# A change to a kernel

A Trainium2 kernel in raw Bass. Each change is traced through the code before it is run; then its result is given, and at the end why.

## The inputs

From the reference program:

~~~python
D_MODEL = 2048
BATCH = 1
SEQ = 128
DEPTH = 1
DEC_BATCH = 1
DEC_SEQ = 512
PAST_LEN = 128
GRID_W = 64
D_RNN = 1024
RNN_BLOCKS = 8
RNN_BS = D_RNN // RNN_BLOCKS
CONV_W = 4
CONV_LEFT = 2
LRU_C = 8.0
N_HEADS = 8
HD = 64
VD = 2 * HD
QK_W = N_HEADS * 2 * HD
ATT_W = N_HEADS * VD
Q_BLOCK = 128
ROPE_BASE = 10000.0
ROPE_AXIS_DIM = HD // 2
N_EXPERTS = 16
D_EXPERT = 1024
EC_FACTOR = 2
EPS = 1e-6
IN_COLS = 2 * D_RNN + 2 * QK_W + ATT_W + 2 * D_MODEL
SPLITS = (D_RNN, 2 * D_RNN, 2 * D_RNN + QK_W, 2 * D_RNN + 2 * QK_W, 2 * D_RNN + 2 * QK_W + ATT_W)
kernel_name = 'hybrid_diffusion_rglru_diffattn_ec'
~~~

The reference program's inputs, by name, type and shape:

~~~text
x_prompt: float32 [1, 128, 2048]
x_sample: float32 [1, 512, 2048]
cache_k: float32 [1, 1, 128, 8, 128]
cache_v: float32 [1, 1, 128, 8, 128]
state_rnn: float32 [1, 1, 2, 1024]
c: float32 [1, 2048]
c_ctx: float32 [2048]
w_mod: float32 [1, 2048, 12288]
b_mod: float32 [1, 12288]
g_pre1: float32 [1, 2048]
g_post1: float32 [1, 2048]
g_pre2: float32 [1, 2048]
g_post2: float32 [1, 2048]
w_in: float32 [1, 2048, 9216]
conv_w: float32 [1, 4, 1024]
conv_b: float32 [1, 1024]
lru_wr: float32 [1, 2, 8, 128, 128]
lru_br: float32 [1, 2, 1024]
lru_wi: float32 [1, 2, 8, 128, 128]
lru_bi: float32 [1, 2, 1024]
lru_lam: float32 [1, 2, 1024]
lam_q1: float32 [1, 64]
lam_k1: float32 [1, 64]
lam_q2: float32 [1, 64]
lam_k2: float32 [1, 64]
g_sub: float32 [1, 128]
w_a_out: float32 [1, 1024, 2048]
w_b_out: float32 [1, 1024, 2048]
w_o: float32 [1, 2048, 2048]
w_router: float32 [1, 2048, 16]
w_e_gate: float32 [1, 16, 2048, 1024]
w_e_up: float32 [1, 16, 2048, 1024]
w_e_down: float32 [1, 16, 1024, 2048]
~~~

## The kernel

This version passes the check below. Parts that the changes do not touch are left out, as marked.

~~~python
from contextlib import ExitStack
import numpy as np
import concourse.bass as bass
from concourse import mybir
F32 = mybir.dt.float32
F32R = mybir.dt.float32r
U32 = mybir.dt.uint32
ALU = mybir.AluOpType
ACT = mybir.ActivationFunctionType
AX = mybir.AxisListType
P = 128
D = 2048
N_LAT, N_CTX = 512, 128
N_TOK = N_LAT + N_CTX
TT = N_TOK // P
HALF = N_TOK // 2
KT = D // P
# ... lines 18 to 30 left out
V_COL, GATE_COL = 4096, 5120
NRAW = 4
NHL = 2
# ... lines 34 to 37 left out
QUADS = [8, 2, 8, 8, 4, 8, NE * 6]
Q_MOD, Q_V, Q_IN, Q_GATE, Q_AB, Q_O, Q_EXP = (sum(QUADS[:i]) for i in range(7))
CW, CB, BR, BI, LAM_, H0, NEG = 0, 4, 5, 7, 9, 11, 13
NPRM = 15
N_PAR = 13
PER_HEAD = 44
# ... lines 44 to 53 stand in the diff
    row, col = (pos // GRID_W).astype(np.float32), (pos % GRID_W).astype(np.float32)
    axis = HD // 2
    inv = (np.float32(10000.0) ** (-np.arange(0, axis, 2, dtype=np.float32) / np.float32(axis))).astype(np.float32)
    ang = np.concatenate([row[:, None] * inv, col[:, None] * inv], axis=-1).astype(np.float32)
# ... lines 58 to 60 left out
class Own:
# ... lines 62 to 70 left out
    def leave(self, count):
        assert self.n - self.start == self.per, (self.n - self.start, self.per)
        self.n, self.off = self.start + count * self.per, 0
def trunk(nc, a, out_ctx, out_lat, out_k, out_v, out_state):
    ctx = ExitStack()
    with ctx:
# ... lines 77 to 90 left out
        UB = D * 4
        raw_at = area(NRAW * UB)
        raw = at("raw", [P, NRAW, D], F32, raw_at)
        split_at = area(NHL * UB)
        w_hi = at("w_hi", [P, NHL, D], F32R, split_at)
        w_lo = at("w_lo", [P, NHL, D], F32R, area(NHL * UB))
        ra, rb = area(KT * N_TOK * 4), area(KT * N_TOK * 4)
        hi = at("hi", [P, KT, N_TOK], F32R, ra)
        lo = at("lo", [P, KT, N_TOK], F32R, rb)
# ... lines 100 to 107 left out
        s0 = top["at"]
        s_end = nc.sbuf_usable_end
        PLACED = {}
        def place(at0, items):
            o, made = at0, {}
            for name, shape, dt in items:
                made[name] = at(name, shape, dt, o)
                PLACED[name] = o
                o += -(-int(np.prod(shape[1:])) * 4 // 64) * 64
            assert o <= s_end, (o, s_end)
            return made
# ... lines 119 to 125 stand in the diff
                       ("lamp", [1, 2, 64], F32), ("lams", [1, 8], F32), ("ones_row", [1, P], F32),
                       ("sp_a", [P, 16], F32), ("sp_b", [P, 16], F32), ("sp_c", [P, 16], F32),
                       ("sp_d", [P, 16], F32), ("A1", [P, 2, KT], F32), ("ones2", [P, 4], F32)])
# ... lines 129 to 132 left out
        c_hl = at("c_hl", [P, KT, 4], F32R, mod_at + 2 * UB)
        A["diag"] = at("diag", [P, 2, P], F32, mod_at + 2 * UB + 256)
        mod_acc = at("mod_acc", [P, 2, D], F32, s0 + 15360)
        acc_hi = at("acc_hi", [P, 2, D], F32R, mod_at)
        acc_lo = [at("acc_lo0", [P, D], F32R, mod_at + 2 * UB), at("acc_lo1", [P, D], F32R, s0)]
        m_row2 = at("m_row2", [2, D], F32, s0)
        assert s0 + 15360 + 2 * UB <= PLACED["rows1"] and mod_at + NMOD * UB <= s_end
        v_stage = at("v_stage", [P, TT, 512], F32, s0)
        stage = at("stage", [P, 2, N_TOK], F32, s0 + TT * 512 * 4)
        C = place(s0, [("rope", [P, 2, N_LAT], F32), ("k_turn", [P, N_LAT], F32), ("q_turn", [P, N_LAT], F32),
# ... lines 143 to 207 left out
        ps = ctx.enter_context(nc.psum_tensor("ps", [P, 8, 512], F32))
# ... lines 209 to 215 left out
        raw_loaded = [sem(f"raw_loaded{i}") for i in range(2 * NRAW)]
        mod_loaded = [sem(f"mod_loaded{i}") for i in range(NMOD)]
        hi_ready = sem("hi_ready")
        lo_ready = sem("lo_ready")
        halves_used = sem("halves_used")
# ... lines 221 to 223 left out
        S = {n: sem(n) for n in (
            "const_set", "c_loaded", "rows_turned", "cols_ready", "c_act", "c_ready", "small_dve", "small_act",
            "lam_val", "lam_spread",
            "sqrt_x", "xn_ready", "x_turned", "xt_act", "xt_dve", "b_loaded", "m_row_ready", "m_stored",
            "zero_stored", "row_act", "mod_used", "mod_hi", "mod_lo", "mod_summed", "rows3_turned", "a1_ready", "tok_hi", "tok_lo",
            "bank_done", "bank_taken", "v_stored", "in_a_done", "in_taken", "in_stored",
# ... lines 230 to 255 left out
        CREDIT = {"mod_used": KT, "m_row_ready": 1, "bank_taken": TT, "v_free": 1, "in_taken": 2, "stage_free": 2,
                  "gate_taken": 2, "g_stage_free": 2, "k_new_free": 1, "o_ready": 1, "o_n_free": 1, "pdT_taken": 1,
                  "mix_done": 2, "ye_ready": 4, "ye_free": 1}
        def give(eng, *names):
            for n in names:
                eng.sem_inc(S[n], CREDIT[n])
        def wait(eng, name, value):
            eng.wait_ge(S[name], value + (LATER[name][1] if name in LATER else CREDIT.get(name, 0)))
        def used(n):
            return 2 * n + 2 * NHL
        def half_of(p):
            return slice(p * 1024, (p + 1) * 1024)
        def split_hi(act, quad, j, fine=False):
            quad, j = quad + j // NRAW, j % NRAW
            u = quad * NRAW + j
            act.wait_ge(raw_loaded[j], (quad + 1) * INC)
            for p in range(2 if fine else 1):
                act.wait_ge(halves_used, 2 * u + (p + 1 if fine else 2))
                s = half_of(p) if fine else slice(0, D)
                act.activation(w_hi[:, j % NHL, s], raw[:, j, s], ACT.Copy).then_inc(hi_ready, 1 if fine else 2)
        def split_lo(dve, quad, j, fine=False):
            quad, j = quad + j // NRAW, j % NRAW
            u = quad * NRAW + j
            for p in range(2 if fine else 1):
                dve.wait_ge(hi_ready, 2 * u + (p + 1 if fine else 2))
                s = half_of(p) if fine else slice(0, D)
                dve.tensor_tensor(w_lo[:, j % NHL, s], raw[:, j, s], w_hi[:, j % NHL, s].bitcast(F32),
                                  ALU.subtract).then_inc(lo_ready, 1 if fine else 2)
# ... lines 284 to 290 left out
        def exp_split_hi(act, e, k):
            first = isinstance(e, int) and e == 0 and k < NEH
            act.wait_ge(raw_loaded[k % NSLOT], exp_loads(e, k))
            act.wait_ge(halves_used, used(Q_EXP * NRAW) if first else 2 * exp_unit(e, k))
            act.activation(we_hi[:, k % NEH, :], raw_slot(k), ACT.Copy).then_inc(hi_ready, 2)
        def exp_split_lo(dve, e, k):
            dve.wait_ge(hi_ready, 2 * exp_unit(e, k) + 2)
            TTn = dve.tensor_tensor
            TTn(we_lo[:, k % NEH, :], raw_slot(k), we_hi[:, k % NEH, :].bitcast(F32), ALU.subtract
                ).then_inc(lo_ready, 2)
        def unit_wait(pe, quad, j):
            pe.wait_ge(lo_ready, 2 * NRAW + 2 * (quad * NRAW + j + 1))
        def mod_w(m):
            return ((w_hi[:, 0, :], w_lo[:, 0, :]), (w_hi[:, 1, :], w_lo[:, 1, :]), (w3_hi[:], w3_lo[:]))[m % 3]
        def tile_hi(act, m):
            act.wait_ge(raw_loaded[m % NRAW], (m // NRAW + 1) * INC)
            for p in range(2):
                if 2 * m + p > 1:
                    act.wait_ge(halves_used, 2 * m + p - 1)
                act.activation(mod_w(m)[0][:, half_of(p)], raw[:, m % NRAW, half_of(p)], ACT.Copy).then_inc(hi_ready, 1)
        def tile_lo(dve, m):
            for p in range(2):
                dve.wait_ge(hi_ready, 2 * m + p + 1)
                dve.tensor_tensor(mod_w(m)[1][:, half_of(p)], raw[:, m % NRAW, half_of(p)],
                                  mod_w(m)[0][:, half_of(p)].bitcast(F32), ALU.subtract).then_inc(lo_ready, 1)
# ... lines 316 to 323 left out
        def change(eng, k, drained=True):
            if drained:
                eng.drain().then_inc(phase, 1)
            else:
                eng.sem_inc(phase, 1)
# ... lines 329 to 331 left out
        def o_bank_wait(eng, ps_, c, i):
            n = (3, 2)[ps_]
            if i < n - 1:
                eng.wait_ge(S["bank_done"], 2 * (TT - 1) + (2 * c if ps_ == 0 else 8 + c) + i + 1)
            else:
                eng.wait_ge(halves_used, used((Q_O + 4 * ps_ + c + 1) * 4))
# ... lines 338 to 341 left out
        def three(pe, out, s_hi, s_lo, m_hi, m_lo, start, stop):
            pe.matmul(out, s_lo, m_hi, start=start, stop=False)
            pe.matmul(out, s_hi, m_lo, start=False, stop=False)
            return pe.matmul(out, s_hi, m_hi, start=False, stop=stop)
        def leave(pe):
            pe.drain().then_inc(phase, 1)
        block = ctx.enter_context(nc.Block())
        @block.sync
        def _(sp):
            def load(quad, j, parts):
                sp.wait_ge(lo_ready, 2 * (quad * NRAW + j + 1))
# ... lines 353 to 363 stand in the diff
                         w[(4 * kq + 2 * i) * P:(4 * kq + 2 * i + 2) * P, bass.ds(c0, 512)].rearrange(
                             "(k p) n -> p k n", p=P)) for i in range(2)]
            def tall(pieces, j, c0):
# ... lines 367 to 375 stand in the diff
                    if k >= NMOD:
                        wait(sp, "mod_used", g * KT + k + 1 - NMOD)
                    else:
                        wait(sp, "mod_used", g * KT)
                        if g:
                            sp.wait_ge(S["mod_summed"], g)
                    sp.dma_start(mod_raw[:, k % NMOD, :], w_mod[k * P:(k + 1) * P, (g + 2) * D:(g + 3) * D]
                                 ).then_inc(mod_loaded[k % NMOD], 16)
            for j in range(4):
                load(Q_IN, j, tall(w_in2, j, j * P))
            for u in range(32):
                mod_tiles(u // 8, u % 8)
                c0 = (u + 4) * P if u < 28 else GATE_COL + (u - 28) * P
                load(Q_IN + u // 4 + 1, u % 4, tall(w_in2, u % 4, c0))
            with sp.Fori(1, 8) as i:
                for j in range(4):
                    load(Q_GATE + i, j, tall(w_in2, j, GATE_COL + (i * 4 + j) * P))
            def w_ab(i, js=range(4)):
                for j in js:
                    load(Q_AB + i, j, tall([a["w_a_out"][0], a["w_b_out"][0]], j, (i * 4 + j) * P))
            w_ab(0, (0, 1))
            zs = d_z.rearrange("(k p) n -> p k n", p=P)
            for i in range(2):
                sp.wait_ge(lo_ready, 2 * (Q_AB * NRAW + 2 + i + 1))
                sp.wait_ge(S["y_stored"], 3 * (i + 1) * 16)
                sp.dma_start(raw[:, 2 + i, 0:3 * N_TOK].rearrange("p (k n) -> p k n", k=3), zs[:, 3 * i:3 * i + 3, :]
                             ).then_inc(S[f"z_loaded{i}"], 16)
            sp.wait_ge(halves_used, used(Q_AB * 4))
            for i, ks in ((1, slice(6, NB)), (0, slice(NB, KT - 1))):
                sp.wait_ge(S[f"z_loaded{i}"], 16)
                sp.wait_ge(*((S["y_stored"], NB * 16) if i else (S["o_stored"], (NH - 1) * 16)))
                sp.dma_start(zT[:, ks, :], zs[:, ks, :]).then_inc(S[f"z_loaded{i}"], 16)
            for i in range(2):
                sp.wait_ge(S["split_in_lo"], 3 * (i + 1))
# ... lines 410 to 418 left out
            sp.wait_ge(phase, 4 * 4)
            for i, v in enumerate((2, 3)):
                sp.dma_start(VL[:, i, :], row(d_vec[v:v + 1, :])).then_inc(S["vec_lat_loaded"], 16)
# ... lines 422 to 435 left out
            def expert(e):
                for k in range(UNITS):
                    u, first = exp_unit(e, k), isinstance(e, int) and k < NSLOT
                    if not first:
                        sp.wait_ge(lo_ready, 2 * u - 6)
                    elif k < NRAW:
                        sp.wait_ge(lo_ready, 2 * u + 2)
                    elif k == 4:
                        sp.wait_ge(halves_used, used(Q_EXP * 4))
                    elif k == 6:
                        sp.wait_ge(S["o_taken"], 20)
                    elif k == 7:
                        sp.wait_ge(S["h2_stored1"], 2 * 16)
# ... lines 449 to 453 left out
                    sp.dma_start(raw_slot(k), src).then_inc(raw_loaded[k % NSLOT], 16)
# ... lines 455 to 457 left out
            for v in range(2):
                sp.wait_ge(lo_ready, 2 * NRAW + 2 * (exp_unit(NE - 1, KT + v) + 1))
                sp.dma_start(G2[:, v, :], row(d_vec[4 + v:5 + v, :])).then_inc(S["g2_loaded"], 16)
        @block.gpsimd
        def _(pool):
            give(pool, "v_free", "stage_free", "g_stage_free", "k_new_free", "o_n_free", "ye_free")
            def plain():
                pool.sem_inc(S["passed"], 1)
            def stored(done, value, free):
                pool.wait_ge(S[done], value)
                pool.sem_inc(S[free], 1)
# ... lines 469 to 481 left out
            loads += [(A["lamv"][0:1, i, :], a[n]) for i, n in enumerate(("lam_q1", "lam_q2", "lam_k1", "lam_k2"))]
# ... lines 483 to 487 left out
            leave(pool)
            for c in range(2):
                wait(pool, "bank_taken", TT * (c + 1))
# ... lines 491 to 493 left out
                pool.dma_start(d_v[:, bass.ds(c * 512, 512)].rearrange("(t p) n -> p t n", p=P), v_stage[:]
                               ).then_inc(S["v_stored"], 16)
                pool.dma_start(heads(out_v[0, 0])[:, bass.ds(c * 512, 512)], v_stage[:, TT - 1, :]
                               ).then_inc(S["v_stored"], 16)
                stored("v_stored", c * 32 + 32, "v_free")
            for u in range(32):
                wait(pool, "in_taken", 2 * (u + 1))
                pool.dma_start(d_proj[u * P:(u + 1) * P, :], stage[:, u % 2, :]).then_inc(S["in_stored"], 16)
                stored("in_stored", (u + 1) * 16, "stage_free")
                if u % 8 == 7:
                    g = u // 8
# ... lines 505 to 511 stand in the diff
            def load_head(h):
                pool.dma_start(C["xr"][:], d_proj[bass.ds(h * P, P), :]).then_inc(S["xr_loaded"], 16)
                for i, w in enumerate(("lru_wr", "lru_wi")):
                    pool.dma_start(C["lru_w"][:, i::2, :], a[w][0].rearrange("d b i j -> (b i) d j")[bass.ds(h * P, P)]
                                   ).then_inc(S["lruw_loaded"], 16)
                turns = (("k", "k_turn", 24, "k_loaded"), ("q_in", "q_turn", 16, "q_loaded"))
                for name, _, n, ready in turns:
                    pool.dma_start(C[name][:], d_proj[bass.ds((h + n) * P, P), :]).then_inc(S[ready], 16)
                pool.dma_start(C["k_past"][:], heads(a["cache_k"][0, 0])[:, bass.ds(h * P, P)]
# ... lines 521 to 523 left out
                for _, turned, n, ready in turns:
                    for r in range(0, P, HD // 2):
                        pool.dma_start(C[turned][r:r + HD // 2, :],
                                       d_proj[bass.ds((h + n) * P + (r ^ (HD // 2)), HD // 2), 0:N_LAT]).then_inc(S[ready], 16)
                pool.dma_start(C["gr"][:], d_proj[bass.ds((h + 8) * P, P), :]).then_inc(S["gr_loaded"], 16)
            def load_values(h):
                pool.dma_start(C["v"][:, 0, :], heads(a["cache_v"][0, 0])[:, bass.ds(h * P, P)]
                               ).then_inc(S["v_loaded"], 16)
                pool.dma_start(C["v"][:, 1:TT + 1, :], d_v[:, bass.ds(h * P, P)].rearrange("(t p) n -> p t n", p=P)
                               ).then_inc(S["v_loaded"], 16)
            def head(h, last):
                def store_gate(j):
                    wait(pool, "gate_taken", 2 * (h * 4 + j) + 2)
                    plain()
                    pool.dma_start(d_proj[bass.ds((h * 4 + 40 + j) * P, P), :], C["g_stage"][:, j % 2, :]
# ... lines 539 to 548 left out
                pool.dma_start(d_z[bass.ds(h * P, P), :], L["li0"][:]).then_inc(S["y_stored"], 16)
# ... lines 550 to 558 left out
                if not last:
                    wait(pool, "o_ready", 2 * h + 2)
                    plain()
                    pool.dma_start(d_z[bass.ds((h + 8) * P, P), :], C["o_n"][:]).then_inc(S["o_stored"], 16)
# ... lines 563 to 593 left out
            pool.wait_ge(halves_used, used((Q_O + 4) * 4))
# ... lines 595 to 630 left out
        def _(act):
# ... lines 632 to 642 left out
            act.activation(c_hl[:, :, 0:2], A["sc"][:].rearrange("p (v k) -> p k v", v=2), ACT.Copy).then_inc(S["c_act"], 1)
            tile_hi(act, 0)
            def square(t):
                act.wait_ge(x_loaded[t % 2], (t // 2 + 1) * 16)
                own.settle()
                own.done(act.activation(A["junk0"][:], x_in[:, t, :], ACT.Square, accum_out=stats[:, t:t + 1]))
                own.settle()
                act.activation(stats[:, 8 + t:9 + t], stats[:, t:t + 1], ACT.Sqrt, bias=eps_col, scale=1.0 / D
                               ).then_inc(S["sqrt_x"], 1)
            def take_x(t):
                for kq in (0, 2):
                    act.wait_ge(S["x_turned"], 4 * t + kq + 1)
                    act.activation(xT[:, 4 * kq:4 * kq + 4, t * P:(t + 1) * P],
                                   ps[:, 4 + kq, :].rearrange("p (k n) -> p k n", k=4), ACT.Copy
                                   ).then_inc(S["xt_act"], 1)
            def tokens(k):
                for v, s in ((0, slice(0, N_LAT)), (1, slice(N_LAT, N_TOK))):
                    own.done(act.activation(xT[:, k, s], xT[:, k, s], ACT.Identity, scale=A["A1"][:, v, k:k + 1],
# ... lines 661 to 693 stand in the diff
            act.activation(A["sp_b"][:], A["sp_a"][:], ACT.Exp, scale=-1.0).then_inc(S["small_act"], 1)
            for kq in range(4):
                split_hi(act, Q_V + 1, kq + 1)
            for u in range(32):
                split_hi(act, Q_IN + u // 4, u % 4 + 1)
                act.wait_ge(S["in_a_done"], u + 1)
                wait(act, "stage_free", u - 1)
                act.activation(stage[:, u % 2, 0:HALF], ps[:, 5, 0:HALF], ACT.Copy).then_inc(S["in_taken"], 1)
                act.wait_ge(halves_used, used(u + Q_IN * 4 + 1))
                act.activation(stage[:, u % 2, HALF:N_TOK], ps[:, 6, 0:HALF], ACT.Copy).then_inc(S["in_taken"], 1)
                if u % 8 == 6:
                    wait(act, "mod_used", (u // 8 + 1) * KT)
                    act.activation(acc_hi[:], mod_acc[:], ACT.Copy).then_inc(S["mod_hi"], 1)
            change(act, 2)
            att = C["att"]
            def branch(k):
                brings = {0: (S["z_loaded0"], 16), 3: (S["z_loaded1"], 16), 6: (S["z_loaded1"], 32), NB: (S["z_loaded0"], 32)}
                if k == 0:
                    act.wait_ge(halves_used, used(Q_AB * 4))
# ... lines 713 to 716 left out
                act.activation(hi[:, k, :], z_tile(k), ACT.Copy).then_inc(S["split_in_hi"], 1)
            def ab_second_hi(p):
                act.wait_ge(raw_loaded[1], (Q_AB + 1) * INC)
                act.wait_ge(halves_used, used(Q_AB * 4))
                act.activation(w_hi[:, 1, half_of(p)], raw[:, 1, half_of(p)], ACT.Copy).then_inc(hi_ready, 1)
            def head(h, final):
                def take(j, half):
# ... lines 724 to 726 left out
                    else:
                        act.wait_ge(halves_used, used(h * 4 + Q_GATE * 4 + j + 1))
                    act.activation(C["g_stage"][:, j % 2, half * HALF:(half + 1) * HALF], ps[:, 5 + half, 0:HALF],
                                   ACT.Copy).then_inc(S["gate_taken"], 1)
# ... lines 731 to 759 left out
                def take_T(qt):
# ... lines 761 to 768 left out
                    else:
                        act.activation(C["pT_ctx"][:], ps[:, 4, 0:P], ACT.Copy).then_inc(S["pdT_taken"], 1)
# ... lines 771 to 836 left out
            def mixed_hi(x, kq, cols):
                for k in range(4 * kq, 4 * kq + 4):
                    if x is hiA and (k == 0 or k >= KT - 2):
                        wait(act, "mix_done", max(k + 1, KT - 2))
                    act.activation(x[:, k, :], mix[:, k, cols], ACT.Copy).then_inc(S["split_in_hi"], 1)
            act.wait_ge(halves_used, used((Q_AB + 4) * 4))
# ... lines 843 to 858 left out
            def square(q):
                t = ORDER[q]
                act.wait_ge(S["x2_ready"], q + 1)
                if q >= 2:
                    act.wait_ge(S[f"h2_stored{q % 2}"], q // 2 * 16)
                own.done(act.activation(h2[:, q % 2, :], t_out[:, t, :], ACT.Square, accum_out=stats[:, 48 + t:49 + t]))
                own.settle()
                act.activation(stats[:, 48 + t:49 + t], stats[:, 48 + t:49 + t], ACT.Sqrt, bias=eps_col, scale=1.0 / D
                               ).then_inc(S["x2_sqrt"], 1)
# ... lines 868 to 917 left out
            def take_xs(e, par):
                b = 4 * par
                act.wait_ge(S["xsT_done"], 2 * e + 1)
                act.activation(xs_hi[:, 0:12, :].rearrange("p (b k) n -> p b (k n)", b=2), ps[:, b + 1:b + 3, 0:6 * CAP],
                               ACT.Copy).then_inc(S["xs_hi_done"], 1)
                act.wait_ge(S["xsT_done"], 2 * e + 2)
                act.activation(xs_hi[:, 12:16, :].rearrange("p k n -> p (k n)"), ps[:, b + 3, 0:4 * CAP],
                               ACT.Copy).then_inc(S["xs_hi_done"], 1)
            def expert(e, par, last):
                a_, b_ = 4 * par, 4 - 4 * par
                for k in range(NEH, UNITS + (0 if last else NEH)):
# ... lines 929 to 932 left out
                    if k == 10:
                        act.wait_ge(halves_used, used(exp_unit(e, 8)))
                        act.activation(E["hid"][0:CAP, :].rearrange("p (b n) -> p b n", b=2), ps[0:CAP, a_:a_ + 2, :],
                                       ACT.Silu).then_inc(S["silu_done"], 1)
                    if k == 17:
                        for h in range(2):
                            act.wait_ge(S["hidT_done"], 2 * e + h + 1)
                            act.activation(hid_hi[:, 4 * h:4 * h + 4, :].rearrange("p k n -> p (k n)"),
                                           ps[:, (a_, b_)[h], 0:4 * CAP], ACT.Copy).then_inc(S["hidT_hi"], 1)
                    if k == 19 and not last:
                        take_xs(e + 1, 1 - par)
                act.wait_ge(halves_used, used(exp_unit(e, UNITS)))
# ... lines 945 to 974 left out
        def _(dve):
            give(dve, "m_row_ready", "bank_taken", "o_ready", "mix_done", "ye_ready")
            dve.sem_inc(lo_ready, 2 * NRAW)
# ... lines 978 to 990 left out
            TTn(c_hl[:, :, 2:4], A["sc"][:].rearrange("p (v k) -> p k v", v=2), c_hl[:, :, 0:2].bitcast(F32), ALU.subtract
                ).then_inc(S["c_ready"], 1)
            tile_lo(dve, 0)
            def norm_diagonal(t):
                dve.wait_ge(S["sqrt_x"], t + 1)
                own.done(dve.reciprocal(stats[:, 16 + t:17 + t], stats[:, 8 + t:9 + t]))
                own.settle()
                TS(A["diag"][:, t % 2, :], ident[:], stats[:, 16 + t:17 + t], None, ALU.mult).then_inc(S["xn_ready"], 1)
            def take_x(t):
                for kq in (1, 3):
# ... lines 1001 to 1009 stand in the diff
                own.settle()
                own.done(TTn(dst, r[:, 2:4, :], dst, ALU.add))
                if g:
                    own.settle()
                    STT(A["A1"][:, :, 8 * h:8 * h + 8], dst, 1.0, A["cols_b"][:, None, 8 * h:8 * h + 8].to_broadcast([P, 2, 8]),
                        ALU.add, ALU.mult).then_inc(S["a1_ready"], 1)
# ... lines 1016 to 1048 stand in the diff
                for t in range(TT):
                    if t < TT - 1:
                        dve.wait_ge(S["bank_done"], c * (TT - 1) + t + 1)
# ... lines 1052 to 1061 stand in the diff
            dve.tensor_reduce(A["lams"][0:1, 0:2], A["lamp"][:], AX.X, ALU.add).then_inc(S["small_dve"], 1)
            dve.wait_ge(S["small_act"], 1)
            own.done(TTn(A["lams"][0:1, 4:5], A["lams"][0:1, 2:3], A["lams"][0:1, 3:4], ALU.subtract))
            own.settle()
# ... lines 1066 to 1089 left out
                                     A["cols2"][:, 0:104].rearrange("p (m b) -> p m b", b=NB)))
            own.settle()
            sdv = sd.rearrange("p (m b) -> p m b", b=NB)
# ... lines 1093 to 1099 stand in the diff
            own.done(dve.tensor_copy(lam_col, ps[:, 7, 0:1]))
            take_values(1)
            def mod_tile(g, k):
                slot = k % NMOD
                per_group = (KT - slot + NMOD - 1) // NMOD
                dve.wait_ge(mod_loaded[slot], 16 * (g * per_group + k // NMOD + 1))
                if k:
                    own.settle()
                for v in range(2):
                    w, c = mod_raw[:, slot, :], A["sc"][:, v * KT + k:v * KT + k + 1]
                    if k == 0:
                        last = TS(mod_acc[:, v, :], w, c, None, ALU.mult)
                    else:
                        last = STT(mod_acc[:, v, :], w, c, mod_acc[:, v, :], ALU.mult, ALU.add)
                    if v == 0:
                        own.done(last)
                own.settle()
                last.then_inc(S["mod_used"], 1)
                wait(dve, "mod_used", g * KT + k + 1)
# ... lines 1119 to 1127 left out
            def mod_row2(g):
                dve.wait_ge(S["b_loaded"], (g + 1) * 16)
                m = m_row2[:].rearrange("p (b n) -> p b n", b=4)
                TTn(m, ps[0:2, 0:4, :], m, ALU.add).then_inc(S["m_row_ready"], 1)
# ... lines 1132 to 1174 left out
            def branch(k):
                dve.wait_ge(S["split_in_hi"], k + 1)
                TTn(lo[:, k, :], z_tile(k), hi[:, k, :].bitcast(F32), ALU.subtract).then_inc(S["split_in_lo"], 1)
            def ab_second_lo(p):
                dve.wait_ge(hi_ready, 2 * (Q_AB * NRAW + 1) + p + 1)
                TTn(w_lo[:, 1, half_of(p)], raw[:, 1, half_of(p)], w_hi[:, 1, half_of(p)].bitcast(F32), ALU.subtract
                    ).then_inc(lo_ready, 1)
# ... lines 1182 to 1350 left out
            def first_norm(ps_):
                ts = ((2, 5), (0, 2))[ps_]
# ... lines 1353 to 1492 left out
            def expert(e, par, last):
                a_, b_ = 4 * par, 4 - 4 * par
                for k in range(NEH, UNITS + (0 if last else NEH)):
# ... lines 1496 to 1499 left out
                    if k == 17:
                        dve.wait_ge(S["silu_done"], e + 1)
                        for h in range(2):
                            if h == 0:
                                dve.wait_ge(S["up_half"], e + 1)
                            else:
                                dve.wait_ge(halves_used, used(exp_unit(e, KT)))
# ... lines 1507 to 1527 left out
                dve.wait_ge(halves_used, used(exp_unit(e, UNITS)))
# ... lines 1529 to 1551 left out
        def _(pe):
            pe.sem_inc(halves_used, 2 * NHL)
            def turn(out, in_, n=P):
                return pe.transpose(out, in_, ident[0:n, 0:n])
            pe.wait_ge(S["c_loaded"], 48)
            turn(ps[:, 7, 0:32], A["rows1"][:], 32).then_inc(S["rows_turned"], 1)
            def turn_x(t):
                pe.wait_ge(S["xn_ready"], t + 1)
                for kq in range(4):
                    if t:
                        pe.wait_ge(S[("xt_act", "xt_dve")[kq % 2]], 2 * (t - 1) + kq // 2 + 1)
                    for k in range(4 * kq, 4 * kq + 4):
# ... lines 1564 to 1592 stand in the diff
                turn(ps[:, 5, 0:105], A["rows2"][:], 105).then_inc(S["rows_turned"], 1)
            def spread_lambda():
                pe.wait_ge(S["lam_val"], 1)
# ... lines 1596 to 1632 stand in the diff
                    s = slice(k * P, (k + 1) * P)
                    wh, wl = w_hi[:, j % 2, s], w_lo[:, j % 2, s]
                    out = ps[:, bank, 0:HALF]
                    pe.matmul(out, wl, hi[:, k, ms], start=(k % 16 == 0), stop=False)
                    pe.matmul(out, wh, lo[:, k, ms], start=False, stop=False)
                    last = pe.matmul(out, wh, hi[:, k, ms], start=False, stop=(k == KT - 1))
# ... lines 1639 to 1645 stand in the diff
                    for v in range(2):
                        pe.matmul(ps[0:2, b, :], sel[:, v, :], acc_hi[:, v, s], start=(v == 0), stop=False)
                        last = pe.matmul(ps[0:2, b, :], sel[:, v, :], acc_lo[v][:, s], start=False, stop=(v == 1))
                last.then_inc(S["mod_summed"], 1)
            pe.wait_ge(S["const_set"], 2)
            with pe.Fori(0, 4) as g:
                for n in range(8):
                    unit_wait(pe, Q_IN + g * 2 + n // 4, n % 4)
                    for half in range(2):
                        wait(pe, "in_taken", (g * 8 + n) * 2 + half - 1)
                        last = unit_piece(n % 4, half, range(KT), 5 + half)
                        last.then_inc(*((S["in_a_done"], 1) if half == 0 else (halves_used, 2)))
                sum_mod(g)
            leave(pe)
            wait(pe, "bank_taken", 2 * TT)
            wait(pe, "in_taken", 2 * 32)
            def head(h, steps):
                def keys():
# ... lines 1664 to 1666 left out
                    turn(ps[:, 4, 0:P], C["k_past"][:])
                    turn(ps[:, 7, 0:P], C["k"][:, N_LAT:]).then_inc(S["kt_done"], 1)
# ... lines 1669 to 1726 left out
                for piece in range(32):
                    j, half, part = piece // 8, piece % 8 // 4, piece % 4
                    if part == 0:
                        if half == 0:
                            unit_wait(pe, Q_GATE + h, j)
                        wait(pe, "gate_taken", (h * 4 + j) * 2 + half - 1)
                    last = unit_piece(j, half, range(4 * part, 4 * part + 4), 5 + half)
                    if part == 3:
                        last.then_inc(*((S["gate_a_done"], 1) if half == 0 else (halves_used, 2)))
# ... lines 1736 to 1743 left out
            def ab_part(j, br, banks, first=False):
# ... lines 1745 to 1757 left out
                last.then_inc(*((S["ab_a"], 1) if br == 0 else (halves_used, 2)))
            wait(pe, "pdT_taken", NH * TT)
            wait(pe, "gate_taken", 2 * 4 * NH - 1)
            unit_wait(pe, Q_AB, 0)
            ab_part(0, 0, ab_banks(0, 0), True)
            wait(pe, "gate_taken", 2 * 4 * NH)
            pe.wait_ge(lo_ready, 2 * NRAW + 2 * (Q_AB * NRAW + 1) + 1)
# ... lines 1765 to 1767 left out
            unit_wait(pe, Q_AB, 1)
            ab_part(1, 1, ab_banks(1, 1))
            for j in (2, 3):
                unit_wait(pe, Q_AB, j)
# ... lines 1772 to 1776 left out
            with pe.Fori(1, 4) as i:
                for j in range(4):
                    unit_wait(pe, Q_AB + i, j)
# ... lines 1780 to 1783 left out
            def o_unit(ps_, c, kq):
                b, n = o_banks(ps_, c)
                x_hi, x_lo = ((hiA, loA), (hiB, loB))[ps_]
                unit_wait(pe, Q_O + 4 * ps_ + c, kq)
                for kk in range(4):
# ... lines 1789 to 1794 left out
                    for i in range(n):
# ... lines 1796 to 1800 left out
                        ts = slice(i * P, (i + 1) * P)
                        last = three(pe, ps[:, b + i, :], x_hi[:, k, ts], x_lo[:, k, ts], w_hi[:, kq % 2, s],
                                     w_lo[:, kq % 2, s], k == 0, k == KT - 1)
                        if k == KT - 1 and i < n - 1:
                            last.then_inc(S["bank_done"], 1)
                last.then_inc(halves_used, 2)
# ... lines 1807 to 1832 left out
            def turn_affinities(q):
# ... lines 1834 to 1836 left out
                turn(ps[0:NE, 7 if q < 3 else 0, 0:P], T["aff"][:]).then_inc(S["affT_done"], 1)
            for c in range(4):
                for kq in range(4):
                    o_unit(0, c, kq)
                    if c == 0 and kq == 3:
                        wait(pe, "mix_done", KT)
                        pe.wait_ge(S["wr_loaded"], 5 * 16)
                        turn(ps[:, 0, 0:64], rrows[:], 64).then_inc(S["rrows_turned"], 1)
# ... lines 1845 to 1939 left out
~~~

## The check

Each version is built for the chip and then run in the instruction-level simulator with its race detector on. The run must end, and the outputs must be finite and agree with the reference within bounds. A version can fail by a data race, a semaphore race, a deadlock, NaN or inf, wrong values, a read of memory that it has not written, or a refusal by the build. The simulator fills memory that was never written with NaN and refuses most reads of bytes that still belong to an earlier tile.

## Change 1, to the kernel above

~~~diff
--- before.py
+++ after.py
@@ -44,10 +44,15 @@
 NMOD = 3
 MOD_TILES = (3, 3, 3, 3, 2, 2, 0, 0)
 MOD_FROM = [sum(MOD_TILES[:n]) for n in range(8)]
-X_LOAD = (1, 4, 8, 13, 17)
-X_SQUARE = (6, 11, 16, 22, 26)
-X_DIAG = (7, 12, 17, 23, 27)
-X_TAKE = (10, 15, 20, 26, 30)
+FIRST = tuple(range(20)) + ("v0",) + tuple(range(20, 32)) + ("v1", "v2", "v3")
+X_LOAD = (1, 2, 4, 6, 9)
+X_SQUARE = (4, 6, 9, 11, 13)
+X_DIAG = (5, 7, 10, 12, 14)
+X_TAKE = (8, 10, 13, 15, 16)
+ROWS_OUT = (9, 16, 26, 33)
+ROWS_TURN = (10, 16, 26)
+COLUMNS = (12, 17, 28, 35)
+TOKENS = {18: (0, 1), 19: (2, 3), 22: (4, 5), 24: (6, 7), 35: tuple(range(8, 16))}
 ORDER = (4, 2, 3, 0, 1)
 def rope_tables():
     pos = np.arange(N_LAT)
@@ -119,7 +124,7 @@
         zT = at("zT", [P, KT, N_TOK], F32, rb)
         x_in = at("x_in", [P, TT, D], F32, ra)
         xT = at("xT", [P, KT, N_TOK], F32, rb)
-        A = place(s0, [("m_row0", [4, D], F32), ("m_row1", [4, D], F32), ("junk0", [P, D], F32),
+        A = place(s0, [("m_row", [4, 4, 1024], F32), ("junk0", [P, D], F32),
                        ("zero", [P, D], F32), ("rows1", [32, P], F32), ("rows2", [105, P], F32),
                        ("rows3", [48, P], F32), ("cols1", [P, 32], F32), ("cols_b", [P, 48], F32), ("cols2", [P, 105], F32),
                        ("cols3", [P, 64], F32), ("sc", [P, 32], F32), ("lamv", [1, 4, 64], F32),
@@ -353,11 +358,6 @@
                 for dst, src in parts:
                     sp.dma_start(dst, src).then_inc(raw_loaded[j], INC // 2)
             w_mod, w_in = a["w_mod"][0], a["w_in"][0]
-            with sp.Fori(0, 2) as g:
-                for k in range(KT):
-                    load(Q_MOD + g * 4 + k // NRAW, k % NRAW,
-                         [(raw[:, k % NRAW, half_of(p)], w_mod[k * P:(k + 1) * P, bass.ds(g * D + p * 1024, 1024)])
-                          for p in range(2)])
             def wide(w, j, kq, c0):
                 v = raw[:, j, :].rearrange("p (k n) -> p k n", k=4)
                 return [(v[:, 2 * i:2 * i + 2, :],
@@ -367,9 +367,17 @@
                 v = raw[:, j, :].rearrange("p (k n) -> p k n", k=KT)
                 return [(v[:, 8 * i:8 * i + 8, :], w[:, bass.ds(c0, P)].rearrange("(k p) n -> p k n", p=P))
                         for i, w in enumerate(pieces)]
-            with sp.Fori(0, 2) as c:
-                for kq in range(4):
-                    load(Q_V + c, kq, wide(w_in, kq, kq, V_COL + c * 512))
+            for u, what in enumerate(FIRST):
+                if isinstance(what, int):
+                    q, kk = what // 8, what % 8
+                    c0 = q % 2 * D + q // 2 * 1024
+                    parts = [(raw[:, u % NRAW, half_of(p)], w_mod[(2 * kk + p) * P:(2 * kk + p + 1) * P, c0:c0 + 1024])
+                             for p in range(2)]
+                else:
+                    parts = wide(w_in, u % NRAW, int(what[1]), V_COL)
+                load(Q_MOD + u // NRAW, u % NRAW, parts)
+            for kq in range(4):
+                load(Q_V + 1, kq, wide(w_in, kq, kq, V_COL + 512))
             w_in2 = [w_in[0:D // 2], w_in[D // 2:D]]
             def mod_tiles(g, n):
                 for k in range(MOD_FROM[n], MOD_FROM[n] + MOD_TILES[n]):
@@ -505,7 +513,7 @@
                     pool.wait_ge(S["mod_summed"], g + 1)
                     pool.dma_start(m_row2[:], a["b_mod"][0:1, (g + 2) * D:(g + 3) * D].to_broadcast([2, D])
                                    ).then_inc(S["b_loaded"], 16)
-                    wait(pool, "m_row_ready", g + 3)
+                    wait(pool, "m_row_ready", g + 5)
                     pool.dma_start(d_mod[:, (g + 2) * D:(g + 3) * D], m_row2[:]).then_inc(S["m_stored"], 16)
             pool.wait_ge(S["zero_stored"], TT * 16)
             change(pool, 2, False)
@@ -661,33 +669,27 @@
                                             bias=A["cols3"][:, 32 * v + k:32 * v + k + 1]))
                 own.settle()
                 act.activation(hi[:, k, :], xT[:, k, :], ACT.Copy).then_inc(S["tok_hi"], 1)
-            def mod_half(g):
-                act.wait_ge(halves_used, used((Q_MOD + g * 4 + 4) * 4))
-                act.activation(A[f"m_row{g}"][:, 1024:2048].rearrange("p (b n) -> p b n", b=2), ps[0:4, 2:4, :], ACT.Copy
-                               ).then_inc(S["row_act"], 1)
-            for m in range(1, 2 * KT + 1):
-                if m < 2 * KT:
-                    tile_hi(act, m)
-                else:
-                    split_hi(act, Q_V, 0, fine=True)
-                if m in X_LOAD:
-                    t = X_LOAD.index(m)
+            def row_half(q):
+                act.wait_ge(halves_used, used(FIRST.index(8 * q + 7) + 1))
+                act.activation(A["m_row"][:, q, 512:1024], ps[0:4, (1, 3, 6, 6)[q], :], ACT.Copy).then_inc(S["row_act"], 1)
+            for u in range(1, len(FIRST)):
+                tile_hi(act, u)
+                if u in X_SQUARE:
+                    square(X_SQUARE.index(u))
+                if u in X_LOAD:
+                    t = X_LOAD.index(u)
                     src = a["x_sample"][0][t * P:(t + 1) * P, :] if t < TT - 1 else a["x_prompt"][0]
                     act.dma_start(x_in[:, t, :], src).then_inc(x_loaded[t % 2], 16)
-                if m == KT:
-                    mod_half(0)
-                if m in X_SQUARE:
-                    square(X_SQUARE.index(m))
-                if m in X_TAKE:
-                    take_x(X_TAKE.index(m))
-            mod_half(1)
-            leave(act)
-            for kq in range(4):
-                for k in range(4 * kq, 4 * kq + 4):
+                if u in X_TAKE:
+                    take_x(X_TAKE.index(u))
+                if u in ROWS_OUT:
+                    row_half(ROWS_OUT.index(u))
+                for k in TOKENS.get(u, ()):
                     if k % 8 == 0:
                         act.wait_ge(S["a1_ready"], k // 8 + 1)
                     tokens(k)
-                split_hi(act, Q_V, kq + 1)
+            leave(act)
+            split_hi(act, Q_V, 4)
             act.wait_ge(S["small_dve"], 1)
             act.activation(A["lams"][0:1, 2:4], A["lams"][0:1, 0:2], ACT.Exp).then_inc(S["small_act"], 1)
             act.wait_ge(S["small_dve"], 2)
@@ -1001,9 +1003,10 @@
                     dve.wait_ge(S["x_turned"], 4 * t + kq + 1)
                     dve.tensor_copy(xT[:, 4 * kq:4 * kq + 4, t * P:(t + 1) * P],
                                     ps[:, 4 + kq, :].rearrange("p (k n) -> p k n", k=4)).then_inc(S["xt_dve"], 1)
-            def mod_columns(g, h):
-                dve.wait_ge(S["rows3_turned"], 2 * g + h + 1)
-                r = ps[:, 4 + 2 * h, 0:32].rearrange("p (k r) -> p r k", r=4)
+            def mod_columns(q):
+                g, h = q % 2, q // 2
+                dve.wait_ge(S["rows3_turned"], q + 1)
+                r = ps[:, (0, 2, 7, 7)[q], 0:32].rearrange("p (k r) -> p r k", r=4)
                 n = 16 * g + 8 * h
                 dst = A["cols3"][:].rearrange("p (v n) -> p v n", v=2)[:, :, n:n + 8]
                 own.done(TTn(dst, r[:, 0:2, :], A["cols_b"][:, None, 16 + n:24 + n].to_broadcast([P, 2, 8]), ALU.add))
@@ -1016,33 +1019,26 @@
             def tokens(k):
                 dve.wait_ge(S["tok_hi"], k + 1)
                 TTn(lo[:, k, :], xT[:, k, :], hi[:, k, :].bitcast(F32), ALU.subtract).then_inc(S["tok_lo"], 1)
-            def mod_half(g):
-                dve.wait_ge(halves_used, used((Q_MOD + g * 4 + 4) * 4) - 1)
-                dve.tensor_copy(A[f"m_row{g}"][:, 0:1024].rearrange("p (b n) -> p b n", b=2), ps[0:4, 0:2, :]
-                                ).then_inc(S["m_row_ready"], 1)
-            for m in range(1, 2 * KT + 1):
-                if m < 2 * KT:
-                    tile_lo(dve, m)
-                else:
-                    split_lo(dve, Q_V, 0, fine=True)
-                if m == 6:
+            def row_half(q):
+                dve.wait_ge(halves_used, used(FIRST.index(8 * q + 7) + 1))
+                dve.tensor_copy(A["m_row"][:, q, 0:512], ps[0:4, (0, 2, 5, 5)[q], :]).then_inc(S["m_row_ready"], 1)
+            for u in range(1, len(FIRST)):
+                tile_lo(dve, u)
+                if u == 5:
                     dve.wait_ge(S["rows_turned"], 2)
                     own.done(dve.tensor_copy(A["cols_b"][:], ps[:, 4, 0:48]))
                     own.done(dve.tensor_copy(A["cols2"][:], ps[:, 5, 0:105]))
                     own.settle()
-                if m == KT:
-                    mod_half(0)
-                if m == X_DIAG[3]:
-                    mod_columns(0, 0)
-                    mod_columns(0, 1)
-                if m in X_DIAG:
-                    norm_diagonal(X_DIAG.index(m))
-                if m in X_TAKE:
-                    take_x(X_TAKE.index(m))
-            mod_half(1)
-            mod_columns(1, 0)
-            mod_columns(1, 1)
-            dve.sem_inc(S["mod_used"], CREDIT["mod_used"])
+                if u in X_DIAG:
+                    norm_diagonal(X_DIAG.index(u))
+                if u in X_TAKE:
+                    take_x(X_TAKE.index(u))
+                if u in ROWS_OUT:
+                    row_half(ROWS_OUT.index(u))
+                if u in COLUMNS:
+                    mod_columns(COLUMNS.index(u))
+                for k in TOKENS.get(u, ()):
+                    tokens(k)
             leave(dve)
             def take_values(c):
                 wait(dve, "v_free", c)
@@ -1052,10 +1048,6 @@
                     else:
                         dve.wait_ge(halves_used, used((Q_V + c + 1) * 4))
                     dve.tensor_copy(v_stage[:, t, :], ps[:, t, :]).then_inc(S["bank_taken"], 1)
-            for kq in range(4):
-                for k in range(4 * kq, 4 * kq + 4):
-                    tokens(k)
-                split_lo(dve, Q_V, kq + 1)
             dve.wait_ge(par_loaded, N_PAR * 16)
             own.done(TTn(A["lamp"][:], A["lamv"][:, 0:2, :], A["lamv"][:, 2:4, :], ALU.mult))
             own.settle()
@@ -1093,7 +1085,9 @@
             own.done(TS(prm_all[:, :, LAM_:LAM_ + 2].rearrange("p b m -> p m b"), sdv, 8.0, None, ALU.mult))
             own.done(TS(prm_all[:, :, NEG:NEG + 2].rearrange("p b m -> p m b"), sdv, -8.0, None, ALU.mult))
             own.done(TS(gsub_col, A["cols2"][:, 104:105], 1.0 - LAM_INIT, None, ALU.mult))
+            split_lo(dve, Q_V, 4)
             take_values(0)
+            dve.sem_inc(S["mod_used"], CREDIT["mod_used"])
             for kq in range(4):
                 split_lo(dve, Q_V + 1, kq + 1)
             dve.wait_ge(S["lam_spread"], 1)
@@ -1564,29 +1558,28 @@
                         last = pe.matmul(ps[:, 4 + kq, (k % 4) * P:(k % 4 + 1) * P], x_in[:, t, k * P:(k + 1) * P],
                                          A["diag"][:, t % 2, :], start=True, stop=True)
                     last.then_inc(S["x_turned"], 1)
-            def mod_tile(m):
-                w = mod_w(m)
+            def mod_tile(u, q, kk):
+                w = mod_w(u)
                 for p in range(2):
-                    pe.wait_ge(lo_ready, 2 * NRAW + 2 * m + p + 1)
-                    if m == KT and p == 0:
-                        wait(pe, "m_row_ready", 1)
-                    if m == KT and p == 1:
-                        pe.wait_ge(S["row_act"], 1)
-                    for n in (2 * p, 2 * p + 1):
-                        s = slice(n * 512, (n + 1) * 512)
-                        pe.matmul(ps[0:4, n, :], c_hl[:, m % KT, :], w[1][:, s], start=(m % KT == 0), stop=False)
-                        last = pe.matmul(ps[0:4, n, :], c_hl[:, m % KT, :], w[0][:, s], start=False, stop=(m % KT == KT - 1))
+                    pe.wait_ge(lo_ready, 2 * NRAW + 2 * u + p + 1)
+                    if q == 2 and kk == 0 and p == 0:
+                        pe.wait_ge(S["xt_act"], 2 * TT)
+                        pe.wait_ge(S["xt_dve"], 2 * TT)
+                    if q == 3 and kk == 0 and p == 0:
+                        wait(pe, "m_row_ready", 3)
+                        pe.wait_ge(S["row_act"], 3)
+                    for n in range(2):
+                        s = slice(p * 1024 + n * 512, p * 1024 + (n + 1) * 512)
+                        out, c = ps[0:4, (0, 2, 5, 5)[q] + n, :], c_hl[:, 2 * kk + p, :]
+                        pe.matmul(out, c, w[1][:, s], start=(kk == 0 and p == 0), stop=False)
+                        last = pe.matmul(out, c, w[0][:, s], start=False, stop=(kk == 7 and p == 1))
                     last.then_inc(halves_used, 1)
-            def turn_rows(g):
-                pe.wait_ge(S["xt_act"], (6, 2 * TT)[g])
-                for h in range(2):
-                    if h == 0:
-                        wait(pe, "m_row_ready", g + 1)
-                    else:
-                        pe.wait_ge(S["row_act"], g + 1)
-                    for k in range(8):
-                        last = turn(ps[:, 4 + 2 * h, 4 * k:4 * k + 4], A[f"m_row{g}"][:, (8 * h + k) * P:(8 * h + k + 1) * P], 4)
-                    last.then_inc(S["rows3_turned"], 1)
+            def turn_rows(q):
+                wait(pe, "m_row_ready", q + 1)
+                pe.wait_ge(S["row_act"], q + 1)
+                for k in range(8):
+                    last = turn(ps[:, (0, 2, 7, 7)[q], 4 * k:4 * k + 4], A["m_row"][:, q, k * P:(k + 1) * P], 4)
+                last.then_inc(S["rows3_turned"], 1)
             def turn_parameters():
                 pe.wait_ge(par_loaded, N_PAR * 16)
                 turn(ps[:, 4, 0:48], A["rows3"][:], 48)
@@ -1596,37 +1589,38 @@
                 pe.matmul(ps[:, 7, 0:1], A["ones_row"][:], A["lams"][0:1, 5:6], start=True, stop=True
                           ).then_inc(S["lam_spread"], 1)
             pe.wait_ge(S["c_ready"], 1)
-            for m in range(2 * KT):
-                mod_tile(m)
-                if m == 3:
+            def values_unit(c, kq, u, w, tok_wait, between=None):
+                pe.wait_ge(lo_ready, 2 * NRAW + 2 * (u + 1))
+                for kk in range(4):
+                    k = 4 * kq + kk
+                    if tok_wait:
+                        pe.wait_ge(S["tok_lo"], k + 1)
+                    s = slice(kk * 512, (kk + 1) * 512)
+                    for t in range(TT):
+                        if k == 0:
+                            wait(pe, "bank_taken", c * TT + t + 1 - TT)
+                        ts = slice(t * P, (t + 1) * P)
+                        last = three(pe, ps[:, t, :], hi[:, k, ts], lo[:, k, ts], w[0][:, s], w[1][:, s], k == 0, k == KT - 1)
+                        if k == KT - 1 and t < TT - 1:
+                            last.then_inc(S["bank_done"], 1)
+                    if kk == 0 and between:
+                        between()
+                last.then_inc(halves_used, 2)
+            for u, what in enumerate(FIRST):
+                if isinstance(what, int):
+                    mod_tile(u, what // 8, what % 8)
+                else:
+                    values_unit(0, int(what[1]), u, mod_w(u), True, (lambda: turn_rows(3)) if what == "v1" else None)
+                if u == 3:
                     turn_parameters()
-                if m in X_DIAG:
-                    turn_x(X_DIAG.index(m))
-                if m == X_TAKE[2]:
-                    turn_rows(0)
-            turn_rows(1)
+                if u in X_DIAG:
+                    turn_x(X_DIAG.index(u))
+                if u in ROWS_TURN:
+                    turn_rows(ROWS_TURN.index(u))
+            spread_lambda()
+            for kq in range(4):
+                values_unit(1, kq, (Q_V + 1) * NRAW + kq, (w_hi[:, kq % NHL, :], w_lo[:, kq % NHL, :]), False)
             leave(pe)
-            def wide(quad, c, first_bank_free, out_sem, tok_wait):
-                for kq in range(4):
-                    unit_wait(pe, quad, kq)
-                    for kk in range(4):
-                        k = 4 * kq + kk
-                        tok_wait(k)
-                        s = slice(kk * 512, (kk + 1) * 512)
-                        for t in range(TT):
-                            if k == 0:
-                                first_bank_free(t)
-                            ts = slice(t * P, (t + 1) * P)
-                            last = three(pe, ps[:, t, :], hi[:, k, ts], lo[:, k, ts], w_hi[:, kq % 2, s],
-                                         w_lo[:, kq % 2, s], k == 0, k == KT - 1)
-                            if k == KT - 1 and t < TT - 1:
-                                last.then_inc(out_sem, 1)
-                    last.then_inc(halves_used, 2)
-            for c in range(2):
-                wide(Q_V + c, c, lambda t: wait(pe, "bank_taken", c * TT + t + 1 - TT), S["bank_done"],
-                     lambda k: pe.wait_ge(S["tok_lo"], k + 1) if c == 0 else None)
-                if c == 0:
-                    spread_lambda()
             def unit_piece(j, half, ks, bank):
                 ms = slice(half * HALF, (half + 1) * HALF)
                 for k in ks:
@@ -1639,7 +1633,7 @@
                 return last
             def sum_mod(g):
                 pe.wait_ge(S["mod_lo"], (g + 1) * 2)
-                wait(pe, "m_row_ready", g + 2)
+                wait(pe, "m_row_ready", g + 4)
                 wait(pe, "bank_taken", 2 * TT)
                 for b in range(4):
                     s = slice(b * 512, (b + 1) * 512)
~~~

### Trace

Step 1. Hunks in order.
- Constants: a 36-entry FIRST (0..19, v0, 20..31, v1, v2, v3) and new schedule tables.
- A: m_row0 and m_row1 become m_row [4,4,1024].
- sync: the mod and first value loads go through FIRST; Q_V+1 is unrolled.
- pool: the m_row_ready wait goes from g+3 to g+5.
- ACT: row_half, reordered square/load, and tokens inside the loop.
- DVE: mod_columns(q) on banks 0, 2, 7, 7; row_half; tokens inside the loop; split_lo(Q_V, 4) and the mod_used credit move later.
- PE: mod_tile on banks 0/1, 2/3, 5/6, 5/6; turn_rows(q); values_unit; one leave(pe) moved after the values.
- sum_mod: the wait goes from g+2 to g+4.

Step 2. Space and layout. The old pair took 8192+8192 bytes per partition; m_row takes 4*1024*4 = 16384. All later offsets stay, so the mod_acc assertion (31744 against rows1 at 32768) is unaffected.

Step 3. Unit counts. FIRST has 36 units and Q_V+1 has four, 40 in all, as before (32+8). `load(Q_MOD + u // NRAW, ...)` gives quads 0..8, and Q_V is 8. Unit u loads after lo_ready 2(u+1); with the credit of 8 that means unit u-4 is split. raw_loaded gets two halves of INC per unit. No later `used(...)` threshold moves.

Step 4. Weight slots. tile_hi waits halves_used 2m+p-1. The start value is 4, and unit m-3 half p ends at 4+2(m-3)+p+1 = 2m+p-1, the slot's previous reader. If m-3 is a value unit, it goes from 2m-2 to 2m at once on its last matmul, so p=0 at 2m-1 also waits for its end. Unit 36 by split_hi waits 74 (units 0..34 done) and writes w_hi slot 0, last read by unit 33. Unit 37 waits 76 and writes slot 1, last read by 34. Unit 38 waits 78, so unit 36 is done.

Step 5. Modulation arithmetic. Unit (q, kk) loads rows (2kk+p)*128, columns q%2*D + q//2*1024, into half p. mod_tile uses `c_hl[:, 2 * kk + p, :]` and columns p*1024+n*512; start only at kk=0, p=0, stop only at kk=7, p=1. mod_columns takes g=q%2, h=q//2, n=16g+8h: q=0..3 give n=0, 16, 8, 24. A1's halves come from q=1 and q=3, each after its shift half. Indices agree.

Step 6. Do any two x loads on one semaphore overlap? Squares are at u=4, 6, 9, 11, 13 and precede the load in an iteration. Load 2 (u=4) follows square(0)'s wait of 16 on x_loaded[0]; load 3 (u=6) follows square(1); load 4 (u=9) follows square(2). No two are in flight on one semaphore.

Step 7. x turns. Diag slot reuse: t=2 at DVE u=10 follows take_x(0) at u=8, which waits x_turned 4; t=3 at 12 follows take_x(1) at 10; t=4 at 14 follows take_x(2) at 13. turn_x(0) overwrites banks 4 and 5 holding the parameters, but it needs xn_ready, issued after the copies at u==5 and a settle. PE blocked in turn_x(1) after unit 7 needs take_x(0) at iteration 8, whose tile_hi needs only units through 5. turn_x(3) after unit 12 needs iteration 13, requiring units through 10. turn_x(4) after 14 needs iteration 15, requiring through 12. All move.

Step 8. Row handoffs. row_half at 9, 16, 26, 33 waits for units 7, 15, 24, 32 (FIRST.index(23)=24, FIRST.index(31)=32), all completed by then. turn_rows(0) after unit 10 reaches mod_columns(0) at 12. Unit 16 waits xt_act and xt_dve 10, supplied by take_x(4) at iteration 16. Unit 25 (q=3) waits row_half(2) at iteration 26; tile_hi(26) needs units through 23 and row_half needs 24, so no cycle. turn_rows(3) inside v1 (u=33) needs row_half(3), which needs only unit 32.

Step 9. PSUM banks. turn_rows(0) and (1) write banks 0 and 2 after m_row_ready shows DVE's read there ended. v0 starts banks 0..4 with the bank_taken wait met by credit alone (t+1 of 5). Are the earlier readers gone? Banks 0 and 2 were read by mod_columns(0) and (1), before a1_ready, tok_hi and tok_lo, which v0 awaits. Banks 1 and 3 were read by ACT under row_act 1 and 2. Bank 4 is covered by xt_act 10. Between v0 and v1 only banks 5, 6 and 7 are touched, so the open value groups keep their bits; the Trainium skill's PSUM page confines a first_mm clear to one bank. q=3 rewrites 5 and 6 after both row_half(2) reads. Bank 7's second turn follows m_row_ready 4, which DVE gives after mod_columns(2)'s bank reads at 28.

Step 10. Tokens over x_in and xT. hi shares ra with x_in, lo shares rb with xT. ACT's take_x(4) awaits only x_turned 19, so turn group 20 looks uncovered. But tokens(0) awaits a1_ready, which follows unit 16's wait on xt_dve 10 and turn_rows(1); DVE's last take awaited 20. That closes it. It also covers xT columns written by DVE. lo[k] replaces xT[k] only after tok_hi k+1. v0 needs tokens 0..3 (iterations 18, 19); v1 needs 4..7 (22, 24); v2 and v3 need 8..15 at 35, whose tile_hi needs units through 32. No wait on v1 is involved.

Step 11. Reused storage. take_values(0) writes v_stage over m_row; mod_columns(3) already awaited rows3_turned 4, so the transposes have read it. mod_raw covers c_hl and diag, and probably w3, whose placement is left out. Its loads now need the mod_used credit, issued after take_values(0) awaited used(36), so unit 35 is finished. The late credit cannot starve the loads ahead of it: sync's Q_IN loads come earlier and need only split units.

Step 12. Tail. DVE reaches split_lo(Q_V, 4) after the small_act exchange; ACT sends that after split_hi of unit 36, needing only PE through 34. PE waits lam_val; its setter is in left-out lines. Unit 40's hi waits for unit 38, which needs take_values(0) only. m_row_ready now holds four increments before mod_row2, so g+4 and g+5 are the old waits plus two. Each engine still adds the same number to phase; no printed wait needs PE's first leave before its values.

Step 13. No fault follows from the printed lines. The riskiest new access is v0's start in banks 0..4 with only the bank_taken credit; `pe.wait_ge(S["tok_lo"], k + 1)`, with the row_act and xt_act waits before it, closes it. What remains is the unseen placement of w3. The forecast is a pass.

Verdict before the run: it passes the check (chance of passing: 86 in 100).

### Result

The version passed the check. It also gave the right result on a Trainium2 chip.

## Why change 1 passed

A near version failed with a data race:

~~~text
PsumBankConflict: PSUM bank conflict (core 0): Activation READ(ps) and the earlier PE WRITE(ps) both use PSUM bank 6, partitions 0-31, and nothing orders them: the earlier instruction is PE instruction #227 and engine Activation is only synchronized with PE instructions through #219.
Prior Instruction I-6725 :  PE Matmult out=[dt.float32@ps_set+3072:[[4096, 4], [1, 512]]] in=[dt.float32r@w_hi_50_set+3584:[[4096, 128], [1, 512]], dt.float32r@c_hl_88_set+4:[[64, 128], [1, 4]]] start_tensor_calc=False stop_tensor_calc=False tile_size=(128, 32) tile_position=(0, 0)  update:S[halves_used]++1
[cut]
~~~

From that version to this one:

~~~diff
--- before.py
+++ after.py
@@ -49,5 +49,5 @@
 X_SQUARE = (4, 6, 9, 11, 13)
 X_DIAG = (5, 7, 10, 12, 14)
-X_TAKE = (8, 10, 13, 15, 17)
+X_TAKE = (8, 10, 13, 15, 16)
 ROWS_OUT = (9, 16, 26, 33)
 ROWS_TURN = (10, 16, 26)
@@ -1563,4 +1563,7 @@
                 for p in range(2):
                     pe.wait_ge(lo_ready, 2 * NRAW + 2 * u + p + 1)
+                    if q == 2 and kk == 0 and p == 0:
+                        pe.wait_ge(S["xt_act"], 2 * TT)
+                        pe.wait_ge(S["xt_dve"], 2 * TT)
                     if q == 3 and kk == 0 and p == 0:
                         wait(pe, "m_row_ready", 3)
~~~

The riskiest place is bank reuse at `FIRST` unit 16. `(0, 2, 5, 5)[q]` sends q=2 sums to banks 5 and 6. `turn_x` fills `ps[:, 4 + kq, :]`, banks 4 to 7; ACT's `take_x` reads 4 and 6, DVE's 5 and 7. The kernel before the change kept modulation sums in banks 0 to 3, clear of the x banks.

The near version had no wait on the takes there. Its message names the PE write at ps+3072, bank 6 (6 × 512), with weights at 3584 = slot 1 (16 % 3), p=1, n=1, and c_hl+4, column k=1. That is kk=0 of unit 16 or, by offsets alone, of unit 25 (25 % 3 = 1); the count settles it, since 1 + 2 + 80 + 8 turns and 17 × 8 modulation matmuls make #227 the last matmul of unit 16. The Activation read is `take_x(4)`, then in iteration 17: it waits only for `x_turned`, `tile_hi(17)` waits only through unit 14, and `row_half(1)` before it only through unit 15, which ends at #219.

Here `pe.wait_ge(S["xt_act"], 2 * TT)` and the `xt_dve` wait hold the first q=2 matmul until all ten takes on each engine are finished. `X_TAKE` 17→16 makes the take earlier in issue order, which can shorten PE's stall; it orders nothing across engines, and either value traces free of a cycle (17 with the waits: not run).

The deciding rule, from the PSUM skill page and the message, is that two engines may not touch one bank × quadrant unordered. The skill page says such a collision returns wrong data with an error; the near version on a chip was not run.

The trace in hindsight. Step 8 quoted the deciding wait ("Unit 16 waits xt_act and xt_dve 10") but tested it only for a cycle; step 9 used it only for bank 4, and banks 5 and 6 at q=2 were never tied to the x takes. Step 8's "all completed by then" is false: at iteration 26 `tile_hi` reaches only unit 23, and it is `row_half`'s own wait that holds for unit 24.

Step 10, "No wait on v1 is involved", is false: `tokens(8)` waits `a1_ready` 2, set by `mod_columns(3)`, which needs `turn_rows(3)` inside v1. It is still no cycle, since that turn follows kk=0, needing only token 4.

Step 12, "needs take_values(0) only", is false: unit 38 also follows `spread_lambda` (`lam_val`) and needs its own `lo_ready`.

Step 11's `mod_raw` and w3 overlap and step 12's `lam_val` setter rest on left-out lines; the pass settles both for the simulator. Step 13 named only w3 as remaining and so left that setter out.

To carry over. When a retimed kernel puts matmul sums into PSUM banks that other engines still drain, find for each first write the PE wait on every drain of those banks. Issue position alone in another engine's loop, without a PE wait that covers the drain, gives no such order.
